# A change to a kernel

A Trainium2 kernel in Tile for eight cores. Each change is traced through the code before it is run; then its result is given, and at the end why.

## The inputs

From the reference program:

~~~python
D_MODEL = 4096
BATCH = 1
SEQ = 256
DEPTH = 1
MIX_WIDTH = 2 * D_MODEL
D_SSM = MIX_WIDTH // 2
SSM_HEADDIM = 64
SSM_HEADS = D_SSM // SSM_HEADDIM
SSM_GROUPS = 8
SSM_HEADS_PER_GROUP = SSM_HEADS // SSM_GROUPS
SSM_STATE = 128
SSM_CHUNK = 128
D_XBC = D_SSM + 2 * SSM_GROUPS * SSM_STATE
D_LRU = MIX_WIDTH - D_SSM
LRU_BLOCK = 256
LRU_HEADS = D_LRU // LRU_BLOCK
LRU_C = 8.0
CONV_WIDTH = 4
NORM_EPS = 1e-5
DEEPNORM_ALPHA = (2.0 * DEPTH) ** 0.25
DEEPNORM_BETA = (8.0 * DEPTH) ** -0.25
SPLIT_SIZES = (D_SSM, D_XBC, SSM_HEADS, D_LRU, D_LRU)
SPLIT_POINTS = tuple(int(v) for v in np.cumsum(SPLIT_SIZES)[:-1])
D_IN_PROJ = sum(SPLIT_SIZES)
kernel_name = "hymba_style_ssd_rglru_deepnorm"
_first_inputs = setup_float32
_narrow_inputs = setup_float32
~~~

The reference program's inputs, by name, type and shape, before any split over the cores:

~~~text
x: bfloat16 [1, 256, 4096]
w_in: bfloat16 [1, 4096, 18496]
ssd_conv_w: bfloat16 [1, 4, 6144]
ssd_conv_b: bfloat16 [1, 6144]
ssd_dt_bias: bfloat16 [1, 64]
ssd_a_log: bfloat16 [1, 64]
ssd_d: bfloat16 [1, 64]
ssd_norm_w: bfloat16 [1, 4096]
lru_conv_w: bfloat16 [1, 4, 4096]
lru_conv_b: bfloat16 [1, 4096]
lru_wa: bfloat16 [1, 16, 256, 256]
lru_ba: bfloat16 [1, 16, 256]
lru_wx: bfloat16 [1, 16, 256, 256]
lru_bx: bfloat16 [1, 16, 256]
lru_lambda: bfloat16 [1, 4096]
w_out: bfloat16 [1, 8192, 4096]
ln_g: bfloat16 [1, 4096]
ln_b: bfloat16 [1, 4096]
~~~

## The kernel

This version passes the check below.

~~~python
import ml_dtypes
import numpy as np
import concourse.bass as bass
import concourse.tile as tile
from concourse import mybir
from concourse.libnrt import PhysicalAddress, get_dma_mask_from_physical, logical_to_physical_core_id
A = mybir.ActivationFunctionType
OP = mybir.AluOpType
BF = mybir.dt.bfloat16
F32 = mybir.dt.float32
ALL = ("core_a", "core_b", "hbm")
ALPHA = 2.0 ** 0.25
EPS = 1e-5
S = 256
KT = 32
GROUPS = [list(range(8))]
def input_shard_spec():
    return {
        "w_out": (None, None, ALL),
        "ssd_dt_bias": (None, ALL),
        "ssd_a_log": (None, ALL),
        "ssd_d": (None, ALL),
        "ssd_norm_w": (None, ALL),
        "lru_conv_w": (None, None, ALL),
        "lru_conv_b": (None, ALL),
        "lru_wa": (None, ALL, None, None),
        "lru_ba": (None, ALL, None),
        "lru_wx": (None, ALL, None, None),
        "lru_bx": (None, ALL, None),
        "lru_lambda": (None, ALL),
        "ln_g": (None, ALL),
        "ln_b": (None, ALL),
    }
def _consts(nc):
    bf = ml_dtypes.bfloat16
    s = np.arange(128)[:, None]
    l = np.arange(256)[None, :]
    strict = (l > s).astype(np.float32)
    causal = (l >= s).astype(np.float32)
    mk = np.concatenate([strict, strict, causal], axis=1)
    sel = np.zeros((24, 8, 128), np.float32)
    for sp in range(3):
        for r in range(8):
            sel[sp * 8 + r, r, :] = 1.0
    e8 = np.zeros((8, 512), np.float32)
    for r in range(8):
        e8[r, r * 64:(r + 1) * 64] = 1.0
    return (
        nc.inline_tensor(np.eye(128).astype(bf), name="c_id"),
        nc.inline_tensor(mk.astype(bf), name="c_mk"),
        nc.inline_tensor(sel.reshape(24, 1024).astype(bf), name="c_sel"),
        nc.inline_tensor(e8.astype(bf), name="c_e8"),
    )
def kernel(tc: tile.TileContext, ins: dict, outs: list) -> None:
    nc = tc.nc
    out = outs[0]
    x = ins["x"]
    w_in = ins["w_in"]
    w_out = ins["w_out"]
    c_id, c_mk, c_sel, c_e8 = _consts(nc)
    with (
        tc.sbuf_pool(name="const", bufs=1) as cp,
        tc.sbuf_pool(name="wst", bufs=13) as wp,
        tc.sbuf_pool(name="work", bufs=1) as kp,
        tc.sbuf_pool(name="rot", bufs=2) as rp,
        tc.psum_pool(name="acc", bufs=2) as pa,
        tc.psum_pool(name="two", bufs=2) as pm,
        tc.psum_pool(name="zg", bufs=2) as pz,
    ):
        ident = cp.tile([128, 128], BF, name="ident")
        pid = nc.sync.partition_id()
        bc_off = pid * 128 + (pid % 2) * 896 + 4096
        def bank(name, shape=(128, 512), dt_=F32):
            return pa.tile(list(shape), dt_, name=name, tag="a")
        xT = cp.tile([128, 16, S], BF, name="xT")
        xG = [cp.tile([128, 8, S], BF, name=f"xG{i}") for i in range(2)]
        ev_s = cp.tile([128, 8, 1024], BF, name="evs")
        ev_l = cp.tile([128, 8, 1024], BF, name="evl")
        stg = [cp.tile([128, 8, 2], F32, name=f"stg{h}") for h in range(2)]
        og = [cp.tile([128, 8, wd], BF, name=f"og{h}") for h, wd in enumerate((512, 256, 256))]
        bcx = cp.tile([128, 2, 256], BF, name="bcx")
        def xk(kt):
            return xT[:, kt, :] if kt < 16 else xG[(kt - 16) // 8][:, kt % 8, :]
        xcs = [None] * 4
        def x_chunk(c, eng, split=1):
            t = rp.tile([128, 2, 512], BF, name="xc", tag="xc", bufs=2)
            w_ = 512 // split
            for i in range(split):
                eng.dma_start(out=t[:, :, i * w_:(i + 1) * w_],
                              in_=x[0, :, c * 512 + i * w_:c * 512 + (i + 1) * w_].rearrange("(h p) c -> p h c", p=128))
            xcs[c] = t
        with tc.collective(replica_groups=GROUPS, sems=10,
                           shared_outs=[ev_s[:], ev_l[:], stg[0][:], stg[1][:], og[0][:], og[1][:], og[2][:], bcx[:],
                                        xG[0][:], xG[1][:]]) as cc, \
                tc.manual_schedule(
                    engines={mybir.EngineType.Pool, mybir.EngineType.Activation, mybir.EngineType.PE}):
            def gather(i, dst, src, pattern):
                inc = cc.remote_dma_broadcast_einops(dst, src, remote_sem=cc.sems[i], repeat=pattern)
                cc.wait_inc(cc.sems[i], inc, acquire=[dst])
            def place(arm):
                r = arm.logical % 8
                return r, [logical_to_physical_core_id(arm.logical - r + i, arm.node_id_4) for i in range(8)]
            def put(arm, phys, r, to, dst, src, sem):
                pa_ = PhysicalAddress.from_phys(phys[to], arm.node_id_4)
                cc.remote_dma(dst, src, remote_sem=cc.sems[sem], pid=pa_.pnc, routing_id=pa_.rid,
                              dma_engine_mask=get_dma_mask_from_physical(phys[r], phys[to]))
            def engines(phys, r, to):
                return bin(get_dma_mask_from_physical(phys[r], phys[to])).count("1")
            nc.scalar.dma_start(out=ident[:], in_=c_id[:, :])
            x_chunk(0, nc.scalar, 2)
            depth = 4
            stream = []
            def load(dst, src):
                d = nc.sync.dma_start(out=dst, in_=src)
                stream.append(d.ins)
                if len(stream) > 16:
                    tc.add_manual_dep(d.ins, stream[-1 - depth].name,
                                      mybir.DependencyInfo(mybir.DependencyClass.Sync, mybir.DependencyReason.DATA),
                                      reason="bounded load queue")
            def w_block(c, off, split=1):
                t = wp.tile([128, 4, 512], BF, name="w", tag="w")
                n = 4 // split
                for i in range(split):
                    r0 = c * 512 + i * n * 128
                    load(
                        t[:, i * n:(i + 1) * n, :],
                        w_in[0, r0:r0 + n * 128, bass.ds(pid * 512 + off, 512)].rearrange("(k p) c -> p k c", p=128))
                return t
            def wo_block(b):
                t = wp.tile([128, 4, 512], BF, name="wo", tag="w")
                load(
                    t[:], w_out[0, b * 512:(b + 1) * 512, :].rearrange("(k p) c -> p k c", p=128))
                return t
            def bc_block(c, k0=0, k1=4, t=None):
                if t is None:
                    t = wp.tile([128, 4, 256], BF, name="wbc", tag="wbc", bufs=4)
                load(
                    t[:, k0:k1, :],
                    w_in[0, c * 512 + k0 * 128:c * 512 + k1 * 128, bass.ds(bc_off + 4096, 256)].rearrange(
                        "(k p) c -> p k c", p=128))
                return t
            prow = cp.tile([66, 128], BF, name="prow")
            dcol8 = cp.tile([8, 1], BF, name="dcol8")
            hb = cp.tile([128, 2, 8], BF, name="hb")
            cw, cb_ = ins["ssd_conv_w"], ins["ssd_conv_b"]
            def params_a(pid):
                dma = nc.gpsimd.dma_start
                for k in range(4):
                    dma(out=prow[k * 4:(k + 1) * 4, :],
                        in_=cw[0, k, bass.ds(pid * 512, 512)].rearrange("(j c) -> j c", c=128))
                off = pid * 128 + (pid % 2) * 896 + 4096
                for k in range(4):
                    dma(out=prow[16 + 2 * k:18 + 2 * k, :],
                        in_=cw[0, k, bass.ds(off, 256)].rearrange("(t c) -> t c", c=128))
                dma(out=prow[24:28, :], in_=cb_[0, bass.ds(pid * 512, 512)].rearrange("(j c) -> j c", c=128))
                dma(out=prow[28:30, :], in_=cb_[0, bass.ds(off, 256)].rearrange("(t c) -> t c", c=128))
            def params_b():
                dma = nc.gpsimd.dma_start
                dma(out=prow[30:34, :], in_=ins["ssd_norm_w"][0, :].rearrange("(j c) -> j c", c=128))
                dma(out=prow[34:50, :], in_=ins["lru_conv_w"][0, :, :].rearrange("k (j c) -> (k j) c", c=128))
                dma(out=prow[50:54, :], in_=ins["lru_conv_b"][0, :].rearrange("(j c) -> j c", c=128))
                dma(out=prow[54:58, :], in_=ins["lru_ba"][0, :, :].rearrange("h (j c) -> (h j) c", c=128))
                dma(out=prow[58:62, :], in_=ins["lru_bx"][0, :, :].rearrange("h (j c) -> (h j) c", c=128))
                dma(out=prow[62:66, :], in_=ins["lru_lambda"][0, :].rearrange("(j c) -> j c", c=128))
                dma(out=dcol8[:], in_=ins["ssd_d"][0, :].unsqueeze(1))
                dma(out=hb[:, 0, :], in_=ins["ssd_dt_bias"][0:1, :].to_broadcast([128, 8]))
                dma(out=hb[:, 1, :], in_=ins["ssd_a_log"][0:1, :].to_broadcast([128, 8]))
            wdt = cp.tile([128, KT, 8], BF, name="wdt")
            sel = cp.tile([24, 1024], BF, name="sel")
            e8 = cp.tile([8, 512], BF, name="e8")
            masks = cp.tile([128, 512 + 256], BF, name="masks")
            mask0 = masks[:, 0:512]
            cmask = masks[:, 512:768]
            lng = cp.tile([128, 2, 512], BF, name="lng")
            xres = cp.tile([128, 2, 512], BF, name="xres")
            wga = cp.tile([128, 2, 2, 256], BF, name="wga")
            wgx = cp.tile([128, 2, 2, 256], BF, name="wgx")
            params_b()
            wxs, wls, wbs = [None] * 8, [None] * 8, [None] * 8
            def need(kind, *cs):
                for c in cs:
                    if kind == "b":
                        wbs[c] = bc_block(c)
                    elif kind == "w":
                        wxs[c] = w_block(c, 4096)
                    else:
                        wls[c] = w_block(c, 10304)
            wxs[0] = wp.tile([128, 4, 512], BF, name="w", tag="w")
            wls[0] = wp.tile([128, 4, 512], BF, name="w", tag="w")
            for i in range(2):
                for t, off in ((wxs[0], 4096), (wls[0], 10304)):
                    load(t[:, 2 * i:2 * i + 2, :],
                         w_in[0, i * 256:(i + 1) * 256, bass.ds(pid * 512 + off, 512)].rearrange(
                             "(k p) c -> p k c", p=128))
                    if t is wxs[0]:
                        wbs[0] = bc_block(0, 2 * i, 2 * i + 2, wbs[0])
            x_chunk(1, nc.sync)
            need("w", 1)
            need("b", 1)
            need("l", 1)
            x_chunk(2, nc.sync)
            xo = rp.tile([128, 2, 2, 128], BF, name="xo", bufs=1)
            for q in range(2):
                load(xo[:, :, q, :], x[0, :, bass.ds(pid * 128 + (2048 + 1024 * q), 128)].rearrange(
                    "(h p) c -> p h c", p=128))
            need("w", 2)
            need("b", 2)
            x_chunk(3, nc.sync)
            need("l", 2)
            need("w", 3)
            need("b", 3)
            need("l", 3)
            need("b", 4, 5)
            need("w", 4, 5)
            need("b", 6, 7)
            load(wdt[:], w_in[0, :, bass.ds(pid * 8 + 10240, 8)].rearrange("(k p) c -> p k c", p=128))
            load(e8[:], c_e8[:, :])
            need("w", 6, 7)
            load(sel[:], c_sel[:, :])
            load(masks[:], c_mk[:, :])
            wzs = [w_block(c, 0) for c in range(8)]
            for h in range(2):
                load(wga[:, h], ins["lru_wa"][0, h].rearrange("(k p) c -> p k c", p=128))
                load(wgx[:, h], ins["lru_wx"][0, h].rearrange("(k p) c -> p k c", p=128))
            need("l", 4, 5, 6, 7)
            wlg = [w_block(c, 14400) for c in range(8)]
            wo_tiles = [wo_block(b) for b in range(16)]
            load(xres[:], x[0, :, bass.ds(pid * 512, 512)].rearrange("(h p) c -> p h c", p=128))
            load(lng[:, 0, :], ins["ln_g"][0:1, :].to_broadcast([128, 512]))
            load(lng[:, 1, :], ins["ln_b"][0:1, :].to_broadcast([128, 512]))
            warm = cp.tile([128, 512], BF, name="warm")
            nc.vector.memset(warm[:], 0.0)
            wps = pm.tile([128, 512], F32, name="wps", tag="m")
            for _ in range(6):
                nc.tensor.matmul(wps[:], lhsT=warm[:, 0:128], rhs=warm[:], start=True, stop=True, skip_group_check=True)
            ones = cp.tile([128, 1], BF, name="ones")
            nc.vector.memset(ones[:], 1.0 / 512.0)
            identf = cp.tile([128, 128], F32, name="identf")
            nc.vector.tensor_copy(identf[:], ident[:])
            mhalf = cp.tile([128, 2], F32, name="mhalf")
            nc.vector.memset(mhalf[:], -0.5)
            epsc = cp.tile([128, 1], F32, name="epsc")
            nc.vector.memset(epsc[:], EPS)
            ps_dt = bank("psdt")
            ps_bc = bank("psbc", (128, 2, 256))
            ps_x = [pa.tile([128, 2, 256], F32, name=f"psx{i}", tag="x") for i in range(2)]
            ps_lx = [pz.tile([128, 2, 256], F32, name=f"pslx{i}", tag="z") for i in range(2)]
            def transposes(c):
                tp = pm.tile([128, 4, 256], BF, name="tp", tag="m")
                for k in range(4):
                    for h in range(2):
                        nc.tensor.transpose(tp[:, k, h * 128:(h + 1) * 128], xcs[c][:, h, k * 128:(k + 1) * 128], ident[:])
                if c == 0:
                    for k in range(4):
                        (nc.vector.tensor_copy if k % 2 == 0 else nc.scalar.copy)(xT[:, k, :], tp[:, k, :])
                    return
                nc.vector.tensor_copy(xT[:, 4 * c:4 * c + 2, :], tp[:, 0:2, :])
                nc.scalar.copy(xT[:, 4 * c + 2:4 * c + 4, :], tp[:, 2:4, :])
            def mm2(ps, n, w_, kt):
                for j in range(n):
                    nc.tensor.matmul(ps[j // 2][:, j % 2, :], lhsT=w_[:, kt % 4, j * 128:(j + 1) * 128], rhs=xk(kt),
                                     start=kt == 0 and j % 2 == 0, stop=kt == KT - 1, skip_group_check=True)
            def projdt(kt):
                for h in range(2):
                    nc.tensor.matmul(ps_dt[:, h * 8:(h + 1) * 8], lhsT=xk(kt)[:, h * 128:(h + 1) * 128],
                                     rhs=wdt[:, kt, :], start=kt == 0 and h == 0, stop=kt == KT - 1,
                                     skip_group_check=True)
            pcol = cp.tile([128, 66], F32, name="pcol")
            dcol = cp.tile([128, 4], F32, name="dcol")
            def col(i):
                return pcol[:, i:i + 1]
            ea = kp.tile([128, 8], F32, name="ea")
            c8 = cp.tile([128, 4], F32, name="c8")
            transposes(0)
            def fam(kind, c):
                for kt in range(4 * c, 4 * c + 4):
                    if kind == "w":
                        mm2(ps_x, 4, wxs[c], kt)
                    elif kind == "b":
                        mm2([ps_bc], 2, wbs[c], kt)
                    else:
                        mm2(ps_lx, 4, wls[c], kt)
            for kt in range(4):
                mm2(ps_x, 4, wxs[0], kt)
                mm2([ps_bc], 2, wbs[0], kt)
                mm2(ps_lx, 4, wls[0], kt)
            transposes(1)
            fam("w", 1)
            fam("b", 1)
            transposes(2)
            fam("l", 1)
            fam("w", 2)
            tpo = pm.tile([128, 2, 256], BF, name="tpo", tag="m")
            for q in range(2):
                for h in range(2):
                    nc.tensor.transpose(tpo[:, q, h * 128:(h + 1) * 128], xo[:, h, q, :], ident[:])
            xown = kp.tile([128, 2, 256], BF, name="xown")
            nc.vector.tensor_copy(xown[:], tpo[:])
            for q in range(2):
                gather(8 + q, xG[q][:], xown[:, q, :], "R p f -> S p R f")
            params_a(nc.gpsimd.partition_id())
            fam("b", 2)
            transposes(3)
            fam("l", 2)
            for kind in "wbl":
                fam(kind, 3)
            for kind, c in ("b", 4), ("b", 5), ("w", 4), ("w", 5):
                fam(kind, c)
            pps = pm.tile([128, 66], BF, name="pps", tag="m")
            nc.tensor.transpose(pps[:], prow[:], ident[0:66, 0:66])
            nc.vector.tensor_copy(pcol[:], pps[:])
            dps = pm.tile([128, 4], F32, name="dps", tag="m")
            for j in range(4):
                nc.tensor.matmul(dps[:, j:j + 1], lhsT=e8[:, j * 128:(j + 1) * 128], rhs=dcol8[:], start=j == 0,
                                 stop=j == 3, skip_group_check=True)
            nc.vector.tensor_copy(dcol[:], dps[:])
            nc.scalar.activation(ea[:], hb[:, 1, :], A.Exp)
            nc.scalar.activation(c8[:], pcol[:, 62:66], A.Softplus, scale=-1.0)
            nc.vector.tensor_scalar(out=c8[:], in0=c8[:], scalar1=-8.0, scalar2=None, op0=OP.mult)
            fam("b", 6)
            fam("b", 7)
            for kt in range(KT):
                projdt(kt)
            fam("w", 6)
            fam("w", 7)
            big = []
            ps_z = [pm.tile([128, 2, 256], F32, name=f"psz{i}", tag="m") for i in range(2)]
            ps_lg = [None, None]
            def mm1(ps, w_, kt, j):
                nc.tensor.matmul(ps[j // 2][:, j % 2, :], lhsT=w_[:, kt % 4, j * 128:(j + 1) * 128], rhs=xk(kt),
                                 start=kt == 0 and j % 2 == 0, stop=kt == KT - 1, skip_group_check=True)
            for name, ps, ws, k0 in (("z", ps_z, wzs, 0), ("lx", ps_lx, wls, 16), ("lg", ps_lg, wlg, 0)):
                big += [(name, ps, ws, kt, j) for kt in range(k0, KT) for j in range(4)]
            def fill(n):
                for _ in range(min(n, len(big))):
                    name, ps, ws, kt, j = big.pop(0)
                    mm1(ps, ws[kt // 4], kt, j)
            def fill_to(name):
                fill(sum(b[0] == name for b in big))
            dt = kp.tile([128, 2, 8], F32, name="dt")
            dtb = kp.tile([128, 2, 8], F32, name="dtb")
            nc.vector.tensor_tensor(out=dtb[:], in0=ps_dt[:, 0:16].rearrange("p (h r) -> p h r", h=2),
                                    in1=hb[:, 0, :].unsqueeze(1).to_broadcast([128, 2, 8]), op=OP.add)
            nc.scalar.activation(dt[:], dtb[:], A.Softplus)
            adt = kp.tile([128, 2, 8], F32, name="adt")
            nc.vector.scalar_tensor_tensor(out=adt[:], in0=dt[:], scalar=-1.0,
                                           in1=ea[:].unsqueeze(1).to_broadcast([128, 2, 8]), op0=OP.mult, op1=OP.mult)
            asp = kp.tile([128, 2, 3, 8], BF, name="asp")
            res1 = kp.tile([128, 2, 8], F32, name="res1")
            res2 = kp.tile([128, 2, 8], F32, name="res2")
            nc.vector.tensor_copy(asp[:, :, 0, :], adt[:])
            nc.vector.tensor_tensor(out=res1[:], in0=adt[:], in1=asp[:, :, 0, :], op=OP.subtract)
            nc.vector.tensor_copy(asp[:, :, 1, :], res1[:])
            nc.vector.tensor_tensor(out=res2[:], in0=res1[:], in1=asp[:, :, 1, :], op=OP.subtract)
            nc.vector.tensor_copy(asp[:, :, 2, :], res2[:])
            fill(8)
            aps = bank("aps", (24, 256), BF)
            for h in range(2):
                nc.tensor.transpose(aps[:, h * 128:(h + 1) * 128], asp[:, h].rearrange("p a b -> p (a b)"), ident[:])
            adtT = kp.tile([24, 256], BF, name="adtT")
            nc.vector.tensor_copy(adtT[:], aps[:])
            cv = kp.tile([128, 6, 256], F32, name="cv", tag="B6")
            xbc = kp.tile([128, 6, 256], BF, name="xbc")
            def first(dst, src, w3, bcol):
                nc.scalar.activation(dst, src, A.Identity, scale=w3, bias=bcol)
            def conv(tiles, after):
                for n in range(0, len(tiles), 2):
                    for d in (1, 2, 3):
                        for dst, src, wcol in tiles[n:n + 2]:
                            nc.vector.scalar_tensor_tensor(out=dst[:, d:256], in0=src[:, 0:256 - d],
                                                           scalar=wcol(3 - d), in1=dst[:, d:256], op0=OP.mult,
                                                           op1=OP.add)
                    after(n)
            for t in range(2):
                first(cv[:, 4 + t, :], ps_bc[:, t, :], col(22 + t), col(28 + t))
            conv([(cv[:, 4 + t, :], ps_bc[:, t, :], lambda k, t=t: col(16 + k * 2 + t)) for t in range(2)], lambda n: None)
            nc.scalar.activation(xbc[:, 4:6, :], cv[:, 4:6, :], A.Silu)
            for arm in tc.SwitchCoreId([mybir.EngineType.Pool], n=512):
                r, phys = place(arm)
                odd = r % 2
                put(arm, phys, r, r, bcx[:, odd, :], xbc[:, 4 + odd, :], 7)
                put(arm, phys, r, r ^ 1, bcx[:, odd, :], xbc[:, 5 - odd, :], 7)
                cc.wait_inc(cc.sems[7], engines(phys, r, r) + engines(phys, r ^ 1, r), acquire=[bcx[:]],
                            expected_ns=3000)
            for j in range(4):
                first(cv[:, j, :], ps_x[j // 2][:, j % 2, :], col(j + 12), col(24 + j))
            fill(6)
            e0 = kp.tile([128, 8, 256], BF, name="e0", tag="e0")
            e1 = kp.tile([128, 8, 128], BF, name="e1", tag="e1")
            for q in range(4):
                fill(14)
                rps = pa.tile([128, 2, 256], F32, name="rps", tag="a")
                for i in range(2):
                    nc.tensor.matmul(rps[:, i, :], lhsT=sel[:, (2 * q + i) * 128:(2 * q + i + 1) * 128], rhs=adtT[:],
                                     start=i == 0, stop=True, skip_group_check=True)
                seg0 = rp.tile([128, 512], F32, name="seg0", tag="seg0")
                nc.vector.tensor_tensor_scan(out=seg0[:], data0=rps[:].rearrange("p a b -> p (a b)"), data1=mask0,
                                             initial=0.0, op0=OP.add, op1=OP.mult)
                seg1 = rp.tile([128, 2, 128], F32, name="seg1", tag="seg1")
                for i in range(2):
                    nc.vector.tensor_tensor_scan(out=seg1[:, i, :], data0=rps[:, i, 128:256], data1=mask0[:, 0:128],
                                                 initial=0.0, op0=OP.add, op1=OP.mult)
                nc.scalar.activation(e0[:, 2 * q:2 * q + 2, :].rearrange("p a b -> p (a b)"), seg0[:], A.Exp)
                nc.scalar.activation(e1[:, 2 * q:2 * q + 2, :], seg1[:], A.Exp)
            conv([(cv[:, j, :], ps_x[j // 2][:, j % 2, :], lambda k, j=j: col(k * 4 + j))
                  for j in range(4)],
                 lambda n: nc.scalar.activation(xbc[:, n:n + 2, :], cv[:, n:n + 2, :], A.Silu))
            fill(34)
            cbp = bank("cbp")
            nc.tensor.matmul(cbp[:, 0:256], lhsT=bcx[:, 0, 0:128], rhs=bcx[:, 1, :], start=True, stop=True,
                             skip_group_check=True)
            nc.tensor.matmul(cbp[:, 256:384], lhsT=bcx[:, 0, 128:256], rhs=bcx[:, 1, 128:256], start=False, stop=True,
                             skip_group_check=True)
            cbm = kp.tile([128, 384], BF, name="cbm")
            nc.vector.tensor_tensor(out=cbm[:, 0:256], in0=cbp[:, 0:256], in1=cmask, op=OP.mult)
            nc.vector.tensor_tensor(out=cbm[:, 256:384], in0=cbp[:, 256:384], in1=cmask[:, 0:128], op=OP.mult)
            fill_to("z")
            xtp = pa.tile([128, 2, 512], BF, name="xtp", tag="x")
            for h in range(2):
                for j in range(4):
                    nc.tensor.transpose(xtp[:, h, j * 128:(j + 1) * 128], xbc[:, j, h * 128:(h + 1) * 128], ident)
            xdt = kp.tile([128, 2, 8, 64], BF, name="xdt")
            for h in range(2):
                nc.vector.tensor_tensor(out=xdt[:, h], in0=xtp[:, h, :].rearrange("p (r c) -> p r c", r=8),
                                        in1=dt[:, h, :].unsqueeze(2).to_broadcast([128, 8, 64]), op=OP.mult)
            m0 = kp.tile([128, 8, 256], BF, name="m0", tag="m0")
            m1 = kp.tile([128, 8, 128], BF, name="m1")
            for q in range(4):
                r2 = slice(2 * q, 2 * q + 2)
                nc.vector.tensor_tensor(out=m0[:, r2, :], in0=e0[:, r2, :],
                                        in1=cbm[:, 0:256].unsqueeze(1).to_broadcast([128, 2, 256]), op=OP.mult)
                nc.vector.tensor_tensor(out=m1[:, r2, :], in0=e1[:, r2, :],
                                        in1=cbm[:, 256:384].unsqueeze(1).to_broadcast([128, 2, 128]), op=OP.mult)
            sz = kp.tile([128, 4, 256], F32, name="sz", tag="sz")
            for i in range(2):
                nc.scalar.activation(sz[:, 2 * i:2 * i + 2, :], ps_z[i][:], A.Silu)
            yg = kp.tile([128, 4, 256], F32, name="yg", tag="yg")
            sq = kp.tile([128, 4, 256], BF, name="sq", tag="sq")
            for j in range(4):
                fill(26 if j == 0 else 8)
                yps = pa.tile([128, 256], F32, name="yps", tag="x")
                for i in range(2):
                    r = 2 * j + i
                    o = yps[i * 64:(i + 1) * 64, :]
                    nc.tensor.matmul(o, lhsT=xdt[:, 0, r, :], rhs=m0[:, r, :], start=True, stop=False,
                                     skip_group_check=True)
                    nc.tensor.matmul(o[:, 128:256], lhsT=xdt[:, 1, r, :], rhs=m1[:, r, :], start=False, stop=True,
                                     skip_group_check=True)
                nc.vector.scalar_tensor_tensor(out=yg[:, j, :], in0=xbc[:, j, :], scalar=dcol[:, j:j + 1], in1=yps[:],
                                               op0=OP.mult, op1=OP.add)
                nc.vector.tensor_tensor(out=yg[:, j, :], in0=yg[:, j, :], in1=sz[:, j, :], op=OP.mult)
                nc.scalar.activation(sq[:, j, :], yg[:, j, :], A.Square)
            fill_to("lx")
            ps_lg[:] = [pm.tile([128, 2, 256], F32, name=f"pslg{i}", tag="m") for i in range(2)]
            msp = pa.tile([128, 2], F32, name="msp", tag="a")
            for h in range(2):
                for j in range(4):
                    nc.tensor.matmul(msp[:, h:h + 1], lhsT=sq[:, j, h * 128:(h + 1) * 128], rhs=ones[:],
                                     start=h == 0 and j == 0, stop=j == 3, skip_group_check=True)
            rstd = kp.tile([128, 2], F32, name="rstd")
            nc.vector.tensor_scalar(out=rstd[:], in0=msp[:], scalar1=EPS, scalar2=None, op0=OP.add)
            nc.gpsimd.tensor_tensor(out=rstd[:], in0=rstd[:], in1=mhalf[:], op=OP.pow)
            fill(14)
            rsb = pa.tile([128, 256], F32, name="rsb", tag="a")
            for h in range(2):
                nc.tensor.matmul(rsb[:, h * 128:(h + 1) * 128], lhsT=rstd[:, h:h + 1].to_broadcast([128, 128]),
                                 rhs=identf[:], start=h == 0, stop=True, skip_group_check=True)
            mixs = kp.tile([128, 4, 256], BF, name="mixs", tag="mix")
            for j in range(4):
                nc.vector.scalar_tensor_tensor(out=mixs[:, j, :], in0=yg[:, j, :], scalar=col(30 + j), in1=rsb[:],
                                               op0=OP.mult, op1=OP.mult)
            u32 = kp.tile([128, 4, 256], F32, name="u32")
            u = kp.tile([128, 4, 256], BF, name="u")
            for j in range(4):
                first(u32[:, j, :], ps_lx[j // 2][:, j % 2, :], col(46 + j), col(50 + j))
            conv([(u32[:, j, :], ps_lx[j // 2][:, j % 2, :], lambda k, j=j: col(34 + k * 4 + j))
                  for j in range(4)], lambda n: nc.scalar.copy(u[:, n:n + 2, :], u32[:, n:n + 2, :]))
            gather(0, ev_s[:], mixs[:].rearrange("p a b -> p (a b)"), "R p f -> S p R f")
            gr = kp.tile([128, 4, 256], F32, name="gr")
            gi = kp.tile([128, 4, 256], F32, name="gi", tag="B6")
            for (wg, bias0, dst) in ((wga, 54, gr), (wgx, 58, gi)):
                for h in range(2):
                    fill(54 if wg is wga and h == 0 else 6)
                    gp = pa.tile([128, 2, 256], F32, name="gp", tag="x")
                    for jo in range(2):
                        for ki in range(2):
                            nc.tensor.matmul(gp[:, jo, :], lhsT=wg[:, h, ki, jo * 128:(jo + 1) * 128],
                                             rhs=u[:, 2 * h + ki, :], start=jo == 0 and ki == 0, stop=ki == 1,
                                             skip_group_check=True)
                    for jo in range(2):
                        nc.scalar.activation(dst[:, 2 * h + jo, :], gp[:, jo, :], A.Sigmoid,
                                             bias=col(bias0 + 2 * h + jo))
            fill_to("lg")
            aa = gr
            th = kp.tile([128, 4, 256], F32, name="th", tag="e0")
            for j in range(4):
                nc.scalar.activation(th[:, j, :], gr[:, j, :], A.Tanh, scale=c8[:, j:j + 1])
            for j in range(4):
                nc.scalar.activation(aa[:, j, :], gr[:, j, :], A.Exp, scale=c8[:, j:j + 1])
            q1 = kp.tile([128, 4, 256], F32, name="q1", tag="m0")
            hh = kp.tile([128, 4, 256], F32, name="hh", tag="yg")
            for i in range(2):
                p2 = slice(2 * i, 2 * i + 2)
                nc.scalar.activation(q1[:, p2, :], aa[:, p2, :], A.Square)
                nc.vector.scalar_tensor_tensor(out=th[:, p2, :], in0=q1[:, p2, :], scalar=1.0, in1=th[:, p2, :],
                                               op0=OP.add, op1=OP.mult)
                nc.vector.tensor_tensor(out=gi[:, p2, :], in0=gi[:, p2, :], in1=u32[:, p2, :], op=OP.mult)
            for i in range(2):
                p2 = slice(2 * i, 2 * i + 2)
                nc.scalar.activation(th[:, p2, :], th[:, p2, :], A.Sqrt, scale=-1.0)
                nc.vector.tensor_tensor(out=th[:, p2, :], in0=th[:, p2, :], in1=gi[:, p2, :], op=OP.mult)
                for j in range(2 * i, 2 * i + 2):
                    nc.vector.tensor_tensor_scan(out=hh[:, j, :], data0=aa[:, j, :], data1=th[:, j, :],
                                                 initial=0.0, op0=OP.mult, op1=OP.add)
            slg = kp.tile([128, 4, 256], F32, name="slg", tag="sz")
            mixl = kp.tile([128, 4, 256], BF, name="mixl", tag="mix")
            for i in range(2):
                nc.scalar.activation(slg[:, 2 * i:2 * i + 2, :], ps_lg[i][:], A.Silu)
                nc.vector.tensor_tensor(out=mixl[:, 2 * i:2 * i + 2, :], in0=slg[:, 2 * i:2 * i + 2, :],
                                        in1=hh[:, 2 * i:2 * i + 2, :], op=OP.mult)
            gather(1, ev_l[:], mixl[:].rearrange("p a b -> p (a b)"), "R p f -> S p R f")
            segs = [(0, 0, 512), (1, 0, 256), (1, 256, 512)]
            ps_o = [pz.tile([128, 512], F32, name="pso0", tag="z"), pz.tile([128, 256], F32, name="pso1", tag="z"),
                    bank("pso2", (128, 256))]
            def omm(sg, ev, half, R, j):
                h, c0, c1 = segs[sg]
                nc.tensor.matmul(ps_o[sg][:], lhsT=ev[:, R, j * 256 + h * 128:j * 256 + h * 128 + 128],
                                 rhs=wo_tiles[half * 8 + R][:, j, c0:c1], start=half == 0 and R == 0 and j == 0,
                                 stop=half == 1 and R == 7 and j == 3, skip_group_check=True)
            def send_to_rank0(sem, dst, src, rows):
                for arm in tc.SwitchCoreId([mybir.EngineType.Pool, mybir.EngineType.SP], n=512):
                    r, phys = place(arm)
                    put(arm, phys, r, 0, dst[:, r, :], src, sem)
                    if r == 0:
                        cc.wait_inc(cc.sems[sem], sum(engines(phys, i, 0) for i in range(8)), acquire=[dst])
                        nc.sync.dma_start(out=rows, in_=dst)
            with tc.manual_schedule(engines={mybir.EngineType.DVE}):
                BOTH = 8
                for R in range(8):
                    for j in range(4):
                        for sg in range(3 if R < BOTH else 1):
                            omm(sg, ev_s, 0, R, j)
                for h in range(2):
                    res = kp.tile([128, 512], F32, name=f"res_{h}", tag=("e1", "sq")[h])
                    mine = [sg for sg in range(3) if segs[sg][0] == h]
                    bs = kp.tile([128, len(mine), 6], F32, name=f"bs{h}")
                    if h == 1:
                        for R in range(BOTH, 8):
                            for j in range(4):
                                for sg in mine:
                                    omm(sg, ev_s, 0, R, j)
                    for n, sg in enumerate(mine):
                        _, c0, c1 = segs[sg]
                        for R in range(8):
                            for j in range(4):
                                omm(sg, ev_l, 1, R, j)
                        nc.vector.scalar_tensor_tensor(out=res[:, c0:c1], in0=xres[:, h, c0:c1], scalar=ALPHA,
                                                       in1=ps_o[sg][:], op0=OP.mult, op1=OP.add)
                        nc.vector.bn_stats(out=bs[:, n, :], in_=res[:, c0:c1])
                    mv = kp.tile([128, 2], F32, name=f"mv{h}")
                    nc.vector.bn_aggr(out=mv[:], in_=bs[:])
                    nc.vector.scalar_tensor_tensor(out=mv[:, 1:2], in0=mv[:, 0:1], scalar=mv[:, 0:1],
                                                   in1=mv[:, 1:2], op0=OP.mult, op1=OP.add)
                    gather(2 + h, stg[h][:], mv[:], "R p f -> S p R f")
                    gst = kp.tile([128, 2], F32, name=f"gst{h}")
                    nc.vector.tensor_reduce(out=gst[:], in_=stg[h][:].rearrange("p r t -> p t r"),
                                            axis=mybir.AxisListType.X, op=OP.add)
                    nc.vector.tensor_scalar(out=gst[:], in0=gst[:], scalar1=0.125, scalar2=None, op0=OP.mult)
                    va = kp.tile([128, 2], F32, name=f"va{h}")
                    nc.vector.scalar_tensor_tensor(out=va[:, 0:1], in0=gst[:, 0:1], scalar=gst[:, 0:1],
                                                   in1=gst[:, 1:2], op0=OP.mult, op1=OP.subtract)
                    nc.scalar.activation(va[:, 1:2], va[:, 0:1], A.Sqrt, scale=-1.0, bias=epsc[:])
                    pieces = [(0, 512)] if h == 0 else [(0, 256), (256, 512)]
                    for n, (c0, c1) in enumerate(pieces):
                        nc.vector.scalar_tensor_tensor(out=res[:, c0:c1], in0=res[:, c0:c1], scalar=gst[:, 0:1],
                                                       in1=lng[:, 0, c0:c1], op0=OP.subtract, op1=OP.mult)
                        if n == 0:
                            nc.vector.reciprocal(va[:, 1:2], va[:, 1:2])
                        ob = kp.tile([128, c1 - c0], BF, name=f"ob{h}{n}")
                        nc.vector.scalar_tensor_tensor(out=ob[:], in0=res[:, c0:c1], scalar=va[:, 1:2],
                                                       in1=lng[:, 1, c0:c1], op0=OP.mult, op1=OP.add)
                        send_to_rank0(4 + h + n, og[h + n][:], ob[:],
                                      out[0, h * 128:(h + 1) * 128, :].rearrange("p (r c) -> p r c", r=8)[:, :, c0:c1])
~~~

## The check

Each version is built for the chip and then run in the instruction-level simulator with its race detector on. The run must end, and the outputs must be finite and agree with the reference within bounds. A version can fail by a data race, a semaphore race, a deadlock, NaN or inf, wrong values, a read of memory that it has not written, or a refusal by the build. The simulator fills memory that was never written with NaN and refuses most reads of bytes that still belong to an earlier tile. Tile gives a tile its slot at its first write; tiles of one tag take their slots in the order in which the code first writes them, while other ready work may be reordered; a deadlock over slots is found when the kernel is built.

## Change 1, to the kernel above

~~~diff
--- before.py
+++ after.py
@@ -3,6 +3,7 @@
 import concourse.bass as bass
 import concourse.tile as tile
 from concourse import mybir
+from concourse.masks import make_identity
 from concourse.libnrt import PhysicalAddress, get_dma_mask_from_physical, logical_to_physical_core_id
 A = mybir.ActivationFunctionType
 OP = mybir.AluOpType
@@ -46,7 +47,6 @@
     for r in range(8):
         e8[r, r * 64:(r + 1) * 64] = 1.0
     return (
-        nc.inline_tensor(np.eye(128).astype(bf), name="c_id"),
         nc.inline_tensor(mk.astype(bf), name="c_mk"),
         nc.inline_tensor(sel.reshape(24, 1024).astype(bf), name="c_sel"),
         nc.inline_tensor(e8.astype(bf), name="c_e8"),
@@ -57,7 +57,7 @@
     x = ins["x"]
     w_in = ins["w_in"]
     w_out = ins["w_out"]
-    c_id, c_mk, c_sel, c_e8 = _consts(nc)
+    c_mk, c_sel, c_e8 = _consts(nc)
     with (
         tc.sbuf_pool(name="const", bufs=1) as cp,
         tc.sbuf_pool(name="wst", bufs=13) as wp,
@@ -68,6 +68,7 @@
         tc.psum_pool(name="zg", bufs=2) as pz,
     ):
         ident = cp.tile([128, 128], BF, name="ident")
+        make_identity(nc, ident[:])
         pid = nc.sync.partition_id()
         bc_off = pid * 128 + (pid % 2) * 896 + 4096
         def bank(name, shape=(128, 512), dt_=F32):
@@ -76,8 +77,8 @@
         xG = [cp.tile([128, 8, S], BF, name=f"xG{i}") for i in range(2)]
         ev_s = cp.tile([128, 8, 1024], BF, name="evs")
         ev_l = cp.tile([128, 8, 1024], BF, name="evl")
-        stg = [cp.tile([128, 8, 2], F32, name=f"stg{h}") for h in range(2)]
-        og = [cp.tile([128, 8, wd], BF, name=f"og{h}") for h, wd in enumerate((512, 256, 256))]
+        stg = [cp.tile([128, 8, 6 * (h + 1)], F32, name=f"stg{h}") for h in range(2)]
+        og = [cp.tile([128, 8, wd], BF, name=f"og{h}") for h, wd in enumerate((512, 128, 192, 192))]
         bcx = cp.tile([128, 2, 256], BF, name="bcx")
         def xk(kt):
             return xT[:, kt, :] if kt < 16 else xG[(kt - 16) // 8][:, kt % 8, :]
@@ -89,8 +90,8 @@
                 eng.dma_start(out=t[:, :, i * w_:(i + 1) * w_],
                               in_=x[0, :, c * 512 + i * w_:c * 512 + (i + 1) * w_].rearrange("(h p) c -> p h c", p=128))
             xcs[c] = t
-        with tc.collective(replica_groups=GROUPS, sems=10,
-                           shared_outs=[ev_s[:], ev_l[:], stg[0][:], stg[1][:], og[0][:], og[1][:], og[2][:], bcx[:],
+        with tc.collective(replica_groups=GROUPS, sems=11,
+                           shared_outs=[ev_s[:], ev_l[:], stg[0][:], stg[1][:], og[0][:], og[1][:], og[2][:], og[3][:], bcx[:],
                                         xG[0][:], xG[1][:]]) as cc, \
                 tc.manual_schedule(
                     engines={mybir.EngineType.Pool, mybir.EngineType.Activation, mybir.EngineType.PE}):
@@ -106,7 +107,6 @@
                               dma_engine_mask=get_dma_mask_from_physical(phys[r], phys[to]))
             def engines(phys, r, to):
                 return bin(get_dma_mask_from_physical(phys[r], phys[to])).count("1")
-            nc.scalar.dma_start(out=ident[:], in_=c_id[:, :])
             x_chunk(0, nc.scalar, 2)
             depth = 4
             stream = []
@@ -188,13 +188,14 @@
             wxs[0] = wp.tile([128, 4, 512], BF, name="w", tag="w")
             wls[0] = wp.tile([128, 4, 512], BF, name="w", tag="w")
             for i in range(2):
+                if i == 1:
+                    x_chunk(1, nc.sync)
                 for t, off in ((wxs[0], 4096), (wls[0], 10304)):
                     load(t[:, 2 * i:2 * i + 2, :],
                          w_in[0, i * 256:(i + 1) * 256, bass.ds(pid * 512 + off, 512)].rearrange(
                              "(k p) c -> p k c", p=128))
                     if t is wxs[0]:
                         wbs[0] = bc_block(0, 2 * i, 2 * i + 2, wbs[0])
-            x_chunk(1, nc.sync)
             need("w", 1)
             need("b", 1)
             need("l", 1)
@@ -231,7 +232,7 @@
             warm = cp.tile([128, 512], BF, name="warm")
             nc.vector.memset(warm[:], 0.0)
             wps = pm.tile([128, 512], F32, name="wps", tag="m")
-            for _ in range(6):
+            for _ in range(5):
                 nc.tensor.matmul(wps[:], lhsT=warm[:, 0:128], rhs=warm[:], start=True, stop=True, skip_group_check=True)
             ones = cp.tile([128, 1], BF, name="ones")
             nc.vector.memset(ones[:], 1.0 / 512.0)
@@ -246,14 +247,20 @@
             ps_x = [pa.tile([128, 2, 256], F32, name=f"psx{i}", tag="x") for i in range(2)]
             ps_lx = [pz.tile([128, 2, 256], F32, name=f"pslx{i}", tag="z") for i in range(2)]
             def transposes(c):
+                if c == 0:
+                    for i in range(2):
+                        tp = pm.tile([128, 2, 256], BF, name="tp", tag="m")
+                        for k in range(2):
+                            for h in range(2):
+                                nc.tensor.transpose(tp[:, k, h * 128:(h + 1) * 128],
+                                                    xcs[0][:, h, (2 * i + k) * 128:(2 * i + k + 1) * 128], ident[:])
+                        nc.vector.tensor_copy(xT[:, 2 * i, :], tp[:, 0, :])
+                        nc.scalar.copy(xT[:, 2 * i + 1, :], tp[:, 1, :])
+                    return
                 tp = pm.tile([128, 4, 256], BF, name="tp", tag="m")
                 for k in range(4):
                     for h in range(2):
                         nc.tensor.transpose(tp[:, k, h * 128:(h + 1) * 128], xcs[c][:, h, k * 128:(k + 1) * 128], ident[:])
-                if c == 0:
-                    for k in range(4):
-                        (nc.vector.tensor_copy if k % 2 == 0 else nc.scalar.copy)(xT[:, k, :], tp[:, k, :])
-                    return
                 nc.vector.tensor_copy(xT[:, 4 * c:4 * c + 2, :], tp[:, 0:2, :])
                 nc.scalar.copy(xT[:, 4 * c + 2:4 * c + 4, :], tp[:, 2:4, :])
             def mm2(ps, n, w_, kt):
@@ -272,19 +279,19 @@
             ea = kp.tile([128, 8], F32, name="ea")
             c8 = cp.tile([128, 4], F32, name="c8")
             transposes(0)
-            def fam(kind, c):
-                for kt in range(4 * c, 4 * c + 4):
+            def fam(kind, c, ks=range(4)):
+                for kt in (4 * c + k for k in ks):
                     if kind == "w":
                         mm2(ps_x, 4, wxs[c], kt)
                     elif kind == "b":
                         mm2([ps_bc], 2, wbs[c], kt)
                     else:
                         mm2(ps_lx, 4, wls[c], kt)
-            for kt in range(4):
-                mm2(ps_x, 4, wxs[0], kt)
-                mm2([ps_bc], 2, wbs[0], kt)
-                mm2(ps_lx, 4, wls[0], kt)
-            transposes(1)
+            for i in range(2):
+                for kind in "wbl":
+                    fam(kind, 0, (2 * i, 2 * i + 1))
+                if i == 0:
+                    transposes(1)
             fam("w", 1)
             fam("b", 1)
             transposes(2)
@@ -460,6 +467,12 @@
             rstd = kp.tile([128, 2], F32, name="rstd")
             nc.vector.tensor_scalar(out=rstd[:], in0=msp[:], scalar1=EPS, scalar2=None, op0=OP.add)
             nc.gpsimd.tensor_tensor(out=rstd[:], in0=rstd[:], in1=mhalf[:], op=OP.pow)
+            u32 = kp.tile([128, 4, 256], F32, name="u32")
+            u = kp.tile([128, 4, 256], BF, name="u")
+            for j in range(4):
+                first(u32[:, j, :], ps_lx[j // 2][:, j % 2, :], col(46 + j), col(50 + j))
+            conv([(u32[:, j, :], ps_lx[j // 2][:, j % 2, :], lambda k, j=j: col(34 + k * 4 + j))
+                  for j in range(4)], lambda n: nc.scalar.copy(u[:, n:n + 2, :], u32[:, n:n + 2, :]))
             fill(14)
             rsb = pa.tile([128, 256], F32, name="rsb", tag="a")
             for h in range(2):
@@ -469,18 +482,12 @@
             for j in range(4):
                 nc.vector.scalar_tensor_tensor(out=mixs[:, j, :], in0=yg[:, j, :], scalar=col(30 + j), in1=rsb[:],
                                                op0=OP.mult, op1=OP.mult)
-            u32 = kp.tile([128, 4, 256], F32, name="u32")
-            u = kp.tile([128, 4, 256], BF, name="u")
-            for j in range(4):
-                first(u32[:, j, :], ps_lx[j // 2][:, j % 2, :], col(46 + j), col(50 + j))
-            conv([(u32[:, j, :], ps_lx[j // 2][:, j % 2, :], lambda k, j=j: col(34 + k * 4 + j))
-                  for j in range(4)], lambda n: nc.scalar.copy(u[:, n:n + 2, :], u32[:, n:n + 2, :]))
             gather(0, ev_s[:], mixs[:].rearrange("p a b -> p (a b)"), "R p f -> S p R f")
             gr = kp.tile([128, 4, 256], F32, name="gr")
             gi = kp.tile([128, 4, 256], F32, name="gi", tag="B6")
-            for (wg, bias0, dst) in ((wga, 54, gr), (wgx, 58, gi)):
-                for h in range(2):
-                    fill(54 if wg is wga and h == 0 else 6)
+            for h in range(2):
+                for (wg, bias0, dst) in ((wga, 54, gr), (wgx, 58, gi)):
+                    fill((18, 16)[h] if wg is wga else 4)
                     gp = pa.tile([128, 2, 256], F32, name="gp", tag="x")
                     for jo in range(2):
                         for ki in range(2):
@@ -519,9 +526,9 @@
                 nc.vector.tensor_tensor(out=mixl[:, 2 * i:2 * i + 2, :], in0=slg[:, 2 * i:2 * i + 2, :],
                                         in1=hh[:, 2 * i:2 * i + 2, :], op=OP.mult)
             gather(1, ev_l[:], mixl[:].rearrange("p a b -> p (a b)"), "R p f -> S p R f")
-            segs = [(0, 0, 512), (1, 0, 256), (1, 256, 512)]
-            ps_o = [pz.tile([128, 512], F32, name="pso0", tag="z"), pz.tile([128, 256], F32, name="pso1", tag="z"),
-                    bank("pso2", (128, 256))]
+            segs = [(0, 0, 512), (1, 0, 384), (1, 384, 512)]
+            ps_o = [pz.tile([128, 512], F32, name="pso0", tag="z"), pz.tile([128, 384], F32, name="pso1", tag="z"),
+                    bank("pso2", (128, 128))]
             def omm(sg, ev, half, R, j):
                 h, c0, c1 = segs[sg]
                 nc.tensor.matmul(ps_o[sg][:], lhsT=ev[:, R, j * 256 + h * 128:j * 256 + h * 128 + 128],
@@ -535,7 +542,7 @@
                         cc.wait_inc(cc.sems[sem], sum(engines(phys, i, 0) for i in range(8)), acquire=[dst])
                         nc.sync.dma_start(out=rows, in_=dst)
             with tc.manual_schedule(engines={mybir.EngineType.DVE}):
-                BOTH = 8
+                BOTH = 3
                 for R in range(8):
                     for j in range(4):
                         for sg in range(3 if R < BOTH else 1):
@@ -557,27 +564,18 @@
                         nc.vector.scalar_tensor_tensor(out=res[:, c0:c1], in0=xres[:, h, c0:c1], scalar=ALPHA,
                                                        in1=ps_o[sg][:], op0=OP.mult, op1=OP.add)
                         nc.vector.bn_stats(out=bs[:, n, :], in_=res[:, c0:c1])
+                    gather(2 + h, stg[h][:], bs[:].rearrange("p n s -> p (n s)"), "R p f -> S p R f")
                     mv = kp.tile([128, 2], F32, name=f"mv{h}")
-                    nc.vector.bn_aggr(out=mv[:], in_=bs[:])
-                    nc.vector.scalar_tensor_tensor(out=mv[:, 1:2], in0=mv[:, 0:1], scalar=mv[:, 0:1],
-                                                   in1=mv[:, 1:2], op0=OP.mult, op1=OP.add)
-                    gather(2 + h, stg[h][:], mv[:], "R p f -> S p R f")
-                    gst = kp.tile([128, 2], F32, name=f"gst{h}")
-                    nc.vector.tensor_reduce(out=gst[:], in_=stg[h][:].rearrange("p r t -> p t r"),
-                                            axis=mybir.AxisListType.X, op=OP.add)
-                    nc.vector.tensor_scalar(out=gst[:], in0=gst[:], scalar1=0.125, scalar2=None, op0=OP.mult)
-                    va = kp.tile([128, 2], F32, name=f"va{h}")
-                    nc.vector.scalar_tensor_tensor(out=va[:, 0:1], in0=gst[:, 0:1], scalar=gst[:, 0:1],
-                                                   in1=gst[:, 1:2], op0=OP.mult, op1=OP.subtract)
-                    nc.scalar.activation(va[:, 1:2], va[:, 0:1], A.Sqrt, scale=-1.0, bias=epsc[:])
-                    pieces = [(0, 512)] if h == 0 else [(0, 256), (256, 512)]
+                    nc.vector.bn_aggr(out=mv[:], in_=stg[h][:].rearrange("p r (n s) -> p (r n) s", s=6))
+                    nc.scalar.activation(mv[:, 1:2], mv[:, 1:2], A.Sqrt, bias=epsc[:])
+                    pieces = [(0, 512)] if h == 0 else [(0, 128), (128, 320), (320, 512)]
                     for n, (c0, c1) in enumerate(pieces):
-                        nc.vector.scalar_tensor_tensor(out=res[:, c0:c1], in0=res[:, c0:c1], scalar=gst[:, 0:1],
+                        nc.vector.scalar_tensor_tensor(out=res[:, c0:c1], in0=res[:, c0:c1], scalar=mv[:, 0:1],
                                                        in1=lng[:, 0, c0:c1], op0=OP.subtract, op1=OP.mult)
                         if n == 0:
-                            nc.vector.reciprocal(va[:, 1:2], va[:, 1:2])
+                            nc.vector.reciprocal(mv[:, 1:2], mv[:, 1:2])
                         ob = kp.tile([128, c1 - c0], BF, name=f"ob{h}{n}")
-                        nc.vector.scalar_tensor_tensor(out=ob[:], in0=res[:, c0:c1], scalar=va[:, 1:2],
+                        nc.vector.scalar_tensor_tensor(out=ob[:], in0=res[:, c0:c1], scalar=mv[:, 1:2],
                                                        in1=lng[:, 1, c0:c1], op0=OP.mult, op1=OP.add)
-                        send_to_rank0(4 + h + n, og[h + n][:], ob[:],
+                        send_to_rank0((4, 5, 6, 10)[h + n], og[h + n][:], ob[:],
                                       out[0, h * 128:(h + 1) * 128, :].rearrange("p (r c) -> p r c", r=8)[:, :, c0:c1])
~~~

### Trace

1. The hunks in the order of the diff.
 - `make_identity` is imported; `c_id` leaves `_consts`, the unpacking and the ACT DMA; `ident` is filled before the collective opens.
 - `stg[h]` grows to `[128, 8, 6]` and `[128, 8, 12]`; `og` becomes four tiles of widths 512, 128, 192, 192; `sems=11`; `og[3]` joins `shared_outs`.
 - `x_chunk(1, nc.sync)` moves between the halves of the block-0 loads.
 - There are five warm matmuls, not six.
 - `transposes(0)` uses two `tp` tiles of tag "m".
 - `fam` takes `ks`; chunk 0 runs in halves with `transposes(1)` between them.
 - The `u32`/`u` convolution moves before `rsb`/`mixs`.
 - The gate loop runs `h` outside; fills change to 18, 4, 16, 4.
 - `segs` becomes 512, 384, 128; `ps_o` follows.
 - `BOTH` goes from 8 to 3.
 - Raw `bs` is gathered; `bn_aggr` runs on `stg`; `gst` and `va` go; half 1 has three pieces with semaphores 5, 6, 10.

2. Identity. Who writes `ident` before the first transpose? `make_identity(nc, ident[:])` does, under the same tile name, ahead of every reader in program order. `ident` is an SBUF tile, so any engine that a mask builder would use can write it, GPSIMD included. The readers `nc.tensor.transpose(..., ident[:])` and `tensor_copy(identf[:], ident[:])` are tracked by tile access. `_consts` returns three values and three are unpacked; no use of `c_id` is left. The body of `make_identity` is not printed; its name and arguments fit the use.

3. `xc` slots. Tag "xc" has two buffers: chunk 0 and chunk 1 take them at once, so the earlier `x_chunk(1)` waits on nothing. Chunk 2 needs chunk 0 to be read by `transposes(0)`, which reads only the ACT-issued load and `ident`. No cycle arises.

4. Tag "m". The order of first writes is wps, tp0a, tp0b, tp1, tp2, tpo, tp3, pps, dps, psz0, psz1, pslg0, pslg1, in two slots. tp0b takes the slot of wps, whose five matmuls precede it on PE. tp1 needs the two copies of tp0a; these depend only on its own transposes. Are the halves right? For i=0, columns 0:256 of `xcs[0]` give `xT[:, 0]` and `xT[:, 1]`; for i=1, `(2 * i + k) * 128` is 256 and 384, giving `xT[:, 2]` and `xT[:, 3]`. All four are written. Each copy pair on DVE and ACT reads one bank, and Tile orders two engines on one bank.

5. Chunk 0 matmuls. Trip i=0 gives kt 0 and 1 for w, b, l; then `transposes(1)`; i=1 gives kt 2 and 3. `start=kt == 0 and j % 2 == 0` fires once per bank: j=0 clears it, j=1 finds the bits clear and overwrites, kt=1 adds. The Trainium skill's PSUM page states that behaviour for `first_mm`. Does `transposes(1)` in between clear an accumulating bank? A transpose clears its own bank, and tp1 lies in tag "m", apart from tags "x", "a" and "z". The banks are 2+2+2+2 = 8, as each tile is at most one bank.

6. Moved convolution. `first(u32...)` reads `ps_lx`, complete after `fill_to("lx")`, which is earlier. `col(46 + j)` is long written. ACT order is now squares, four Identity activations, two copies of `u`, then the sigmoids; each copy waits on the DVE convolution, which waits only on the Identities. Does DVE need something that ACT issues later? `mixs` needs `yg`, `rsb` and `pcol`, none from later ACT work. Pool does the `pow` and then gather 0. No cycle.

7. Gates. The order is (h0, wga), (h0, wgx), (h1, wga), (h1, wgx), with bias `col(bias0 + 2 * h + jo)` going to the matching `dst`. Every one of the four `gr` and four `gi` columns is written. The fills sum to 42 where 72 stood. Does any lg matmul go missing? With fill(14), 56 of 128 are out, and `fill_to("lg")` issues the other 72 before `slg` reads `ps_lg`. Tag "x" still takes four `gp` tiles in turn.

8. Output segments. `ps_o` tiles are 2048, 1536 and 512 bytes, each inside a bank. `omm` uses `c0:c1` of 0:512, 0:384, 384:512, matching those widths. In each bank the first matmul is R=0, j=0 of half 0, the only one with `start`.

9. `BOTH = 3` and the weight slots. Tag "w" has 13 slots and there are 16 `wo` tiles. wo0..wo12 fill all 13 once the lg weights are released. The first phase uses R=0..2 for sg 0, 1, 2, so wo0, wo1, wo2 end there; R=3..7 run sg 0 only, so wo3..wo7 live on until h=1. Then h=0 needs wo8..wo15. Do they fit? Live are 5 + 8 = 13. wo13, wo14, wo15 take the slots of wo0, wo1, wo2, whose last readers precede the h=0 pass on PE. This is exact with no slack, and `BOTH = 2` would have locked up. `load` bounds wo13 only by wo9; `xres` and `lng` come after wo15 and are needed only by DVE later. It closes.

10. Coverage for sg 1 and 2: R=0..2 early, `range(BOTH, 8)` = 3..7 in h=1, then half 1 R=0..7, with stop at R=7, j=3. All 64 terms are summed.

11. Statistics. h=0: `mine` is [0], so `bs` is `[128, 1, 6]` and the gather moves 6 floats into `stg[0][:, R, :]`. h=1: `mine` is [1, 2], 12 floats. Both fit the new shapes. `"p r (n s) -> p (r n) s"` with s=6 gives `[128, 8, 6]` and `[128, 16, 6]`; strides 12 and 6 merge evenly. Each `bs` column is written by `bn_stats` before the gather.

12. Are unequal 384 and 128 segments averaged wrongly? The six numbers per segment are what `bn_aggr` already combined; if they carry counts, the weighting is exact, and the rank average of old code is no longer needed. The Trainium skill does not describe this instruction's layout. Half 0 has equal counts anyway. A residual doubt stays for half 1, small because six values per call suggest count, mean and spread for two streams.

13. `activation(mv[:, 1:2], mv[:, 1:2], A.Sqrt, bias=epsc[:])` computes sqrt(var + eps) with the sign positive now, since `va` held mean squared minus the second moment and needed `scale=-1.0`. The DVE reciprocal follows. The first piece multiplies by `lng` before it and uses the reciprocal after. Values agree. No use of `gst` or `va` remains.

14. Final sends. h=0: index 0, semaphore 4, width 512. h=1: n=0,1,2 give `og[1..3]`, semaphores 5, 6, 10, widths 128, 192, 192, pieces 0:128, 128:320, 320:512. Does 10 collide? Gathers use 0–3, 8, 9, `bcx` uses 7; `sems=11` allows index 10. Each is waited once by rank 0 for the sum over eight senders. All 512 columns are written.

15. Space. Weights 61440, `const` 83008, `work` 51072, `rot` 11264: 206784 bytes against about 212992. That is about 6,000 bytes spare; `stg` added only 448 bytes.

16. Weighing. No fault follows from the printed lines. The riskiest point is the 13-slot fit under `BOTH = 3`, closed by `range(3 if R < BOTH else 1)`, which ends wo0..wo2 before h=0 needs wo13..wo15; next comes `bn_aggr` over unequal segments. The forecast is that the version passes.

Verdict before the run: it passes the check (chance of passing: 88 in 100).

### Result

The version passed the check.

## Why change 1 passed

A near version deadlocked:

~~~text
concourse.bass_interp.DeadlockException: Deadlock detected!
Tile wo_292 (needed by I-293, InstDMACopy from kernel.py::114) is waiting for a slot of tag 'w' of pool 'wst' (bufs=13); all of that tag's slots are held by wo_266, wo_268, wo_270, wo_272, wo_274, wo_276, wo_278, wo_280, wo_282, wo_284, wo_286, wo_288, wo_290.
If the tiles on a line above must be live at the same time, raise bufs= for their tag or give some of them another tag.
Core 0, ins I-2929, InstMatmult from kernel.py::534 deadlocked waiting for instruction I-293, InstDMACopy from kernel.py::114 to complete in instruction I-2929
[cut]
~~~

From that version to this one:

~~~diff
--- before.py
+++ after.py
@@ -543,5 +543,5 @@
                         nc.sync.dma_start(out=rows, in_=dst)
             with tc.manual_schedule(engines={mybir.EngineType.DVE}):
-                BOTH = 2
+                BOTH = 3
                 for R in range(8):
                     for j in range(4):
~~~

The tightest place is tag "w": `wst` has `bufs=13`, and `wo_tiles` asks for 16 tiles. In the first loop `for sg in range(3 if R < BOTH else 1)` finishes wo0 to wo(BOTH-1); the later ones are read again in the `h == 1` pass. Meanwhile the `h == 0` pass reads wo8 to wo15 for `ev_l`, and `h == 1` reads those again, so none of them is freed before it.

With `BOTH = 3`, wo3 to wo7 plus wo8 to wo15 make 5 + 8 = 13, exactly the slots. wo13, wo14 and wo15 take those of wo0, wo1 and wo2, whose last matmuls come earlier on PE.

With `BOTH = 2` the need is 6 + 8 = 14. The message fits: wo_292 finds no slot and the 13 holders run from wo_266 to wo_290. If wo_292 is wo15, as the count implies, these are wo2 to wo14. wo2 to wo7 wait for the `h == 1` matmuls, which follow in PE order the `h == 0` matmul that needs wo15; that is likely the blocked `InstMatmult` I-2929.

The rule is the message's: a tile waits until a slot of its tag is free. Before the change `BOTH = 8` freed wo0 to wo7 in the first loop, leaving 8 live. The near version gave no program; the pass is a simulator result.

On a chip. No chip run of this version is shown, and a pass in the simulator leaves that open.

The trace in hindsight. The forecast was right. Step 9 decided it: it counted 5 + 8 = 13 live tiles, named the slots of wo0, wo1 and wo2 as those reused, and predicted that `BOTH = 2` would lock up, which the near run shows. Recounted and in agreement: 42 fills against 72 with `fill_to("lg")` issuing the remaining 72, 64 terms per output segment, 206784 bytes, 448 bytes of growth. Step 2 rested on the unprinted body of `make_identity`, and step 12 on a guess that the six `bn_stats` numbers carry counts. The pass settles both for the simulator: the identity is good, and `bn_aggr` over segments of 384 and 128 agrees within the check's bounds.

To carry over. When a change splits a loop so that weight tiles are read again in a later pass, count the tiles of that tag live across the middle pass against `bufs`, including those loaded there and kept for later.
